# Rebalancing the expert-score phase: which engine computes the low parts, where the owner dots and gathers go, and moving the gate and GELU reloads to the sync queue

A Trainium2 kernel in raw Bass, reviewed for correctness before it was run.

## The reference

~~~python
import math
import jax, jax.numpy as jnp
from jax import lax
import numpy as np
D_MODEL = 1024
BATCH = 1
SEQ = 512
DEPTH = 1
CHUNK = 64
N_HEADS = D_MODEL // 128
HEAD_DIM = 64
ATT_W = N_HEADS * HEAD_DIM
Q_BLOCK = 128
CONV_C = D_MODEL // 2
CONV_K = 31
PEER_HEADS = 8
PEER_DK = 128
PEER_DHALF = PEER_DK // 2
N_KEYS = 128
N_EXPERTS = N_KEYS * N_KEYS
PEER_TOPK = 16
PEER_BLOCK = 128
ALPHA = (2.0 * DEPTH) ** 0.25
BETA = (8.0 * DEPTH) ** -0.25
LN_EPS = 1e-5
SPLIT_SIZES = (ATT_W, ATT_W, ATT_W, N_HEADS, CONV_C, CONV_C, D_MODEL, D_MODEL)
IN_WIDTH = int(sum(SPLIT_SIZES))
kernel_name = "hybrid_fox_conformer_peer_block"
def layer_norm(x, gain=None, bias=None):
    xf = x.astype(jnp.float32)
    mu = jnp.mean(xf, axis=-1, keepdims=True)
    var = jnp.mean(jnp.square(xf - mu), axis=-1, keepdims=True)
    y = (xf - mu) * lax.rsqrt(var + LN_EPS)
    if gain is not None:
        y = y * gain.astype(jnp.float32) + bias.astype(jnp.float32)
    return y.astype(x.dtype)
def modulate(x, shift, scale):
    return layer_norm(x) * (1.0 + scale) + shift
def fox_attention(q, k, v, logf):
    B, S, H, Dh = q.shape
    nblk = S // Q_BLOCK
    scale = 1.0 / math.sqrt(Dh)
    F = jnp.cumsum(logf.astype(jnp.float32), axis=1).transpose(0, 2, 1)
    qh = q.transpose(0, 2, 1, 3)
    kh = k.transpose(0, 2, 1, 3)
    vh = v.transpose(0, 2, 1, 3)
    qb = qh.reshape(B, H, nblk, Q_BLOCK, Dh).transpose(2, 0, 1, 3, 4)
    Fb = F.reshape(B, H, nblk, Q_BLOCK).transpose(2, 0, 1, 3)
    key_pos = jnp.arange(S)
    def one_block(args):
        qi, Fi, bi = args
        s = jnp.einsum('bhqd,bhkd->bhqk', qi, kh).astype(jnp.float32) * scale
        s = s + Fi[..., :, None] - F[..., None, :]
        q_pos = bi * Q_BLOCK + jnp.arange(Q_BLOCK)
        s = jnp.where(key_pos[None, :] <= q_pos[:, None], s, -jnp.inf)
        p = jax.nn.softmax(s, axis=-1).astype(vh.dtype)
        return jnp.einsum('bhqk,bhkd->bhqd', p, vh)
    o = lax.map(one_block, (qb, Fb, jnp.arange(nblk)))
    return o.transpose(1, 0, 3, 2, 4).reshape(B, S, H * Dh)
def causal_depthwise_conv(x, w, b):
    C = x.shape[-1]
    xp = jnp.pad(x, ((0, 0), (CONV_K - 1, 0), (0, 0)))
    y = lax.conv_general_dilated(xp, w[:, None, :].astype(x.dtype), window_strides=(1,),
                                 padding='VALID', dimension_numbers=('NWC', 'WIO', 'NWC'),
                                 feature_group_count=C)
    return y + b
def peer(h, w_q, sub_keys, u_tab, v_tab):
    B, S, D = h.shape
    T = B * S
    hf = h.reshape(T, D)
    q = (hf @ w_q).reshape(T, PEER_HEADS, 2, PEER_DHALF).astype(jnp.float32)
    scores = jnp.einsum('thpd,pnd->thpn', q, sub_keys.astype(jnp.float32))
    sv, si = lax.top_k(scores, PEER_TOPK)
    cand = (sv[:, :, 0, :, None] + sv[:, :, 1, None, :]).reshape(T, PEER_HEADS, PEER_TOPK * PEER_TOPK)
    cv, ci = lax.top_k(cand, PEER_TOPK)
    ia = ci // PEER_TOPK
    ib = ci % PEER_TOPK
    e_idx = (jnp.take_along_axis(si[:, :, 0], ia, axis=-1) * N_KEYS
             + jnp.take_along_axis(si[:, :, 1], ib, axis=-1))
    gates = jax.nn.softmax(cv, axis=-1)
    nb = T // PEER_BLOCK
    xb = hf.reshape(nb, PEER_BLOCK, D)
    eb = e_idx.reshape(nb, PEER_BLOCK, PEER_HEADS, PEER_TOPK)
    gb = gates.reshape(nb, PEER_BLOCK, PEER_HEADS, PEER_TOPK)
    def one_block(args):
        xi, ei, gi = args
        ue = jnp.take(u_tab, ei, axis=0)
        a = jnp.einsum('thkd,td->thk', ue, xi)
        wgt = (jax.nn.gelu(a.astype(jnp.float32)) * gi).astype(xi.dtype)
        ve = jnp.take(v_tab, ei, axis=0)
        return jnp.einsum('thk,thkd->td', wgt, ve)
    out = lax.map(one_block, (xb, eb, gb))
    return out.reshape(B, S, D)
def setup_inputs(seed: int = 0) -> dict:
    key = jax.random.key(seed)
    ks = jax.random.split(key, 24)
    f32 = jnp.float32
    nrm = lambda k, shp: jax.random.normal(k, shp, f32)
    L, D = DEPTH, D_MODEL
    return {
        "x": nrm(ks[0], (BATCH, SEQ, D)),
        "c": nrm(ks[1], (BATCH, D)),
        "w_mod": nrm(ks[2], (L, D, 6 * D)) * (0.5 * D ** -0.5),
        "b_mod": nrm(ks[3], (L, 6 * D)) * 0.02,
        "w_in": nrm(ks[4], (L, D, IN_WIDTH)) * D ** -0.5,
        "b_f": jax.random.uniform(ks[5], (L, N_HEADS), f32, 1.0, 5.0),
        "conv_w": nrm(ks[6], (L, CONV_K, CONV_C)) * CONV_K ** -0.5,
        "conv_b": nrm(ks[7], (L, CONV_C)) * 0.02,
        "conv_ln_g": 1.0 + 0.02 * nrm(ks[8], (L, CONV_C)),
        "conv_ln_b": 0.02 * nrm(ks[9], (L, CONV_C)),
        "w_attn_out": nrm(ks[10], (L, ATT_W, D)) * (ATT_W ** -0.5 * BETA),
        "w_conv_out": nrm(ks[11], (L, CONV_C, D)) * (CONV_C ** -0.5 * BETA),
        "w_out": nrm(ks[12], (L, D, D)) * (D ** -0.5 * BETA),
        "ln1_g": 1.0 + 0.02 * nrm(ks[13], (L, D)),
        "ln1_b": 0.02 * nrm(ks[14], (L, D)),
        "peer_wq": nrm(ks[15], (L, D, PEER_HEADS * PEER_DK)) * D ** -0.5,
        "peer_sub_keys": nrm(ks[16], (L, 2, N_KEYS, PEER_DHALF)) * PEER_DHALF ** -0.5,
        "peer_u": nrm(ks[17], (L, N_EXPERTS, D)) * D ** -0.5,
        "peer_v": nrm(ks[18], (L, N_EXPERTS, D)) * BETA,
        "ln2_g": 1.0 + 0.02 * nrm(ks[19], (L, D)),
        "ln2_b": 0.02 * nrm(ks[20], (L, D)),
    }
def reference(x, c, w_mod, b_mod, w_in, b_f, conv_w, conv_b, conv_ln_g, conv_ln_b,
              w_attn_out, w_conv_out, w_out, ln1_g, ln1_b, peer_wq, peer_sub_keys,
              peer_u, peer_v, ln2_g, ln2_b):
    B, S, D = x.shape
    offsets = [int(o) for o in np.cumsum(SPLIT_SIZES)[:-1]]
    for l in range(DEPTH):
        mod = (jax.nn.silu(c) @ w_mod[l] + b_mod[l])[:, None, :]
        sh1, sc1, g1, sh2, sc2, g2 = jnp.split(mod, 6, axis=-1)
        u = modulate(x, sh1, sc1)
        z = u @ w_in[l]
        q, k, v, f_logit, ca, cb, ga, gb = jnp.split(z, offsets, axis=-1)
        logf = jax.nn.log_sigmoid((f_logit + b_f[l]).astype(jnp.float32))
        attn = fox_attention(q.reshape(B, S, N_HEADS, HEAD_DIM),
                             k.reshape(B, S, N_HEADS, HEAD_DIM),
                             v.reshape(B, S, N_HEADS, HEAD_DIM), logf)
        y_a = attn @ w_attn_out[l]
        hconv = ca * jax.nn.sigmoid(cb)
        hconv = causal_depthwise_conv(hconv, conv_w[l], conv_b[l])
        hconv = jax.nn.silu(layer_norm(hconv, conv_ln_g[l], conv_ln_b[l]))
        y_b = hconv @ w_conv_out[l]
        merged = jax.nn.sigmoid(ga) * y_a + jax.nn.sigmoid(gb) * y_b
        out = merged @ w_out[l]
        x = layer_norm(ALPHA * x + (1.0 + g1) * out, ln1_g[l], ln1_b[l])
        u2 = modulate(x, sh2, sc2)
        y_p = peer(u2, peer_wq[l], peer_sub_keys[l], peer_u[l], peer_v[l])
        x = layer_norm(ALPHA * x + (1.0 + g2) * y_p, ln2_g[l], ln2_b[l])
    return x
_drawn_inputs = setup_inputs
def setup_inputs(seed=0):
    import zlib
    import numpy as np
    out = dict(_drawn_inputs(seed))
    spreads = {}
    factors = {'conv_b': 3.061, 'conv_ln_g': 3.967, 'conv_ln_b': 4.261, 'ln2_g': 2.835, 'ln2_b': 2.949}
    for name, (base, spread) in spreads.items():
        noise = np.random.default_rng([zlib.crc32(name.encode()), seed]).standard_normal(out[name].shape)
        drawn = base * np.exp(spread * noise) if base else spread * noise
        out[name] = __import__('jax').numpy.asarray(drawn.astype(out[name].dtype))
    for name, factor in factors.items():
        out[name] = (out[name] * factor).astype(out[name].dtype)
    return out
~~~

## The kernel before

This version passed the check below.

Parts that the change does not touch are left out, as marked.

~~~python
from contextlib import ExitStack
import concourse.bass as bass
from concourse import mybir
F32 = mybir.dt.float32
F32R = mybir.dt.float32r
I32 = mybir.dt.int32
U32 = mybir.dt.uint32
ALU = mybir.AluOpType
ACT = mybir.ActivationFunctionType
AX = mybir.AxisListType.X
P = 128
D = 1024
T = 512
KD = D // P
TT = T // P
HEADS = 8
DH = 64
AW = HEADS * DH
AT = AW // P
CC = 512
CT = CC // P
TAPS = 31
PH = 8
NK = 128
TOPK = 16
MODT = 6 * D // P
EPS = 1e-5
ALPHA = 2.0 ** 0.25
NEG = -3.0e38
HALF = D // 2
Q0, K0, F0, V0, C0, G0 = 0, 4, 8, 9, 13, 21
Y0, O0, W0, NBLK = 37, 45, 53, 61
RAW = 4
SPL = 3
STREAM = [("mod", 0), ("mod", 8), ("mod", 1), ("mod", 9), ("w", 0), ("mod", 2), ("w", 1), ("mod", 10), ("w", 2)]
# ... lines 36 to 41 left out
AT_STREAM = {e: s for s, e in enumerate(STREAM)}
RECTS = [(0, 1, 16), (1, 1, 8), (2, 2, 5), (4, 4, 3), (8, 8, 1)]
NCAND = sum(na * nb for _, na, nb in RECTS)
CH = NK
GR = 8
TD = TT - 1
TN = TD * P
TB = 32
NTB = TN // TB
TOK = 4
WIDE = 8
NBT = P // TOK
NG = CH // GR
SLOTS = PH * TOPK
RING = 8
QUAD = 32
PRE_S, PRE_L, FILL = 18, 16, 8
assert TT * PRE_S + TD * PRE_L + FILL == CH
PS = 8
VR = 4
DOT_S, DOT_G = 16, 8
DOT_GROUPS = 3
W_GROUP = DOT_GROUPS
V_GROUP = W_GROUP + 1
assert TD * (DOT_S + PRE_L) + FILL + DOT_G * DOT_GROUPS == SLOTS
def build(nc, x, cb, b_modc, w_modt, wblk, b_fc, conv_wc, conv_vec, keys_t, u_t, u_tab, v_tab, rows, out):
    with ExitStack() as ctx:
        KB = 1024
        base = (nc.sbuf_base + 31) // 32 * 32
        def sb(name, shape, dt, kb):
            return nc.alloc_sbuf_tensor_at(name, shape, dt, offset=base + int(kb * KB))
        def sem(name):
            return ctx.enter_context(nc.semaphore(name))
        bank = [ctx.enter_context(nc.psum_tensor(f"bank{i}", [P, 512], F32)) for i in range(8)]
        act_hi = sb("act_hi", [P, KD, T], F32R, 0)
        act_lo = sb("act_lo", [P, KD, T], F32R, 16)
        raw = sb("raw", [P, RAW, D], F32, 32)
        whi = sb("whi", [P, SPL, D], F32R, 48)
        wlo = sb("wlo", [P, SPL, D], F32R, 60)
        whi0 = sb("whi0", [P, D], F32R, 141)
        wlo0 = sb("wlo0", [P, D], F32R, 145)
        xres = sb("xres", [P, TT, D], F32, 72)
        prob = sb("prob", [P, 1280], F32, 72)
# ... lines 85 to 172 left out
        gates_dram = nc.dram_tensor("gates_by_key", [NTB, P, NK, TB], F32, kind="Internal").ap()
        gel_dram = nc.dram_tensor("gelu_ahead", [CH // 4, P, 4, TN], F32, kind="Internal").ap()
        x1_dram = nc.dram_tensor("x_after_first", [TT, P, D], F32, kind="Internal").ap()
# ... lines 176 to 284 left out
        class Chain:
            def __init__(self, eng, s):
                self.eng, self.s, self.n = eng, s, 0
            def link(self, ins):
                self.n += 1
                ins.then_inc(self.s, 1)
                self.eng.wait_ge(self.s, self.n)
        def need(eng, s, value):
            if value > 0:
                eng.wait_ge(s, value)
        def v_slot(n, last):
            if last and 8 <= n < 12:
                return vhi2[:, n - 8, :], vlo2[:, n - 8, :]
            return vhi[:, n % VR, :], vlo[:, n % VR, :]
        def v_before(n, last):
            if last and n >= 8:
                return n - 8 if n >= 12 else None
            return n - VR
        def w_parts(n):
            return (whi0, wlo0) if n == 0 else (whi[:, n % SPL, :], wlo[:, n % SPL, :])
        Y_BANK = (0, 2, 6, 4)
        PV_BANK = ((2, 3, 4), (0, 1, 5))
        TILES = list(range(V0)) + list(range(C0, Y0))
        z_bank = {n: (n % 3 if n < V0 else (n - C0) % 4 if n < G0 else (n - G0) % 3) for n in TILES}
        by_dve = [n for n in TILES if n == F0 or (C0 <= n < G0 and (n - C0) % 2 == 0)]
        by_act = [n for n in TILES if n not in by_dve]
        def z_wait(pe, n):
            last = [m for m in TILES if m < n and z_bank[m] == z_bank[n]]
            if last:
                m = last[-1]
                if m in by_dve:
                    pe.wait_ge(z_dve, by_dve.index(m) + 1)
                else:
                    pe.wait_ge(z_act, by_act.index(m) + 1)
        def tri(q):
            return P * q * (q + 1) // 2
        v_half = v_tab.rearrange("(c e) (h d) -> c h e d", e=P, h=2)
        def on_pool(c):
            return c > 3 and c % 3 == 2
        def low_before(c):
            theirs = sum(on_pool(i) for i in range(c))
            return c - theirs, theirs
        def dots_beside(c):
            n, c0 = 0, PRE_S
            for t in range(1, TT):
                n += min(max(0, c - c0 - 1 - (PRE_S - DOT_S)), DOT_S)
                c0 += PRE_S
                if t > 1:
                    n += min(max(0, c - c0 - 2), PRE_L)
                    c0 += PRE_L
            return n + min(max(0, c - c0 - 2), PRE_L + FILL)
        block = ctx.enter_context(nc.Block())
        @block.sync
        def _(sp):
            sp.dma_start(cs[:], cb.broadcast_to([P, D])).then_inc(c_in, 16)
            for s in range(RAW):
                sp.dma_start(raw[:, s, :], w_modt[STREAM[s][1]]).then_inc(raw_in[s], 16)
                sp.dma_start(xres[:, s, :], x[s * P:(s + 1) * P, :]).then_inc(x_in[s], 16)
            for dst, src in ((bmod[:], b_modc), (bf[:], b_fc), (convw[:], conv_wc), (convv[:], conv_vec)):
                sp.dma_start(dst, src).then_inc(small_in, 16)
            def stream(s):
                kind, n = STREAM[s]
                if s >= RAW:
                    sp.wait_ge(raw_free, s - RAW + 1)
                sp.dma_start(raw[:, s % RAW, :], w_modt[n] if kind == "mod" else wblk[n]).then_inc(raw_in[s % RAW], 16)
            s_f = AT_STREAM[("w", C0 + 2)]
            for s in range(RAW, s_f):
                stream(s)
            sp.wait_ge(f_ready, 1)
            for h in range(HEADS):
                sp.dma_start(qa[DH:DH + 1, h, :], frow[h:h + 1, 0, :]).then_inc(aug_in, 16)
                sp.dma_start(ka[DH + 1:DH + 2, h, :], frow[h:h + 1, 1, :]).then_inc(aug_in, 16)
            for s in range(s_f, len(STREAM)):
                stream(s)
            sp.wait_ge(const_r, 2)
# ... lines 360 to 362 left out
            def load_u(c):
                vector, pool_own = low_before(c - RAW + 1)
                need(sp, u_lo, vector)
                need(sp, u_lo_pool, pool_own)
                sp.dma_start(raw[:, c % RAW, :], u_t[c]).then_inc(u_in[c % RAW], 16)
            def load_v(g, k, half):
                n, c = half * GR + k, GR * g + k
                need(sp, v_lo, 16 * g + n - VR + 1)
                src = v_half[c, half]
                sp.dma_start(vraw[:, n % VR, :], src).then_inc(v_in[n % VR], 16)
            sp.wait_ge(raw_free, len(STREAM))
            def store_gel(m):
                sp.wait_ge(gel_r, 4 * m + 4)
                sp.dma_start(gel_dram[m], gelz[:, m % 2 * 4:m % 2 * 4 + 4, :]).then_inc(gel_out[m % 2], 16)
            for c in range(CH):
                load_u(c)
                if c % 4 == 3 and c > 3:
                    store_gel(c // 4 - 1)
            for i in range(2):
                sp.wait_ge(stage_out[i], 16 * (NTB // 2))
            for k in range(VR):
                load_v(0, k, 0)
            store_gel(CH // 4 - 1)
            def group(g):
                for k in range(GR):
                    if g > 0 or k >= VR:
                        load_v(g, k, 0)
                for k in range(GR):
                    load_v(g, k, 1)
            for g in range(NG - 2):
                group(g)
            sp.wait_ge(x1_out, 16)
            sp.dma_start(xfin[:, 0:TD, :], x1_dram[1:TT].rearrange("t p d -> p t d")).then_inc(x1_in, 16)
            sp.dma_start(xfin[:, TD, :], x1_dram[0]).then_inc(x1_in, 16)
            group(NG - 2)
            for k in range(GR):
                load_v(NG - 1, k, 0)
            sp.wait_ge(w_mul, CH)
            for i in range(2):
                sp.dma_start(rows2[:, 1 + i, :], rows[2 + i:3 + i].broadcast_to([P, D])).then_inc(fin_in, 16)
            for k in range(GR):
                load_v(NG - 1, k, 1)
            for i, t in enumerate((TD, 0, 1)):
                sp.wait_ge(y_p, i + 1)
                r = (t + 1) % TT * P
                sp.dma_start(out[r:r + P, :], xfin[:, t, :]).then_inc(y_out, 16)
            for half in range(2):
                sp.wait_ge(y_r, half + 1)
                cut = slice(half * HALF, (half + 1) * HALF)
                sp.dma_start(out[TD * P:TT * P, cut], xfin[:, TD - 1, cut]).then_inc(y_out, 16)
            sp.wait_ge(y_out, 16 * (TT + 1))
        @block.gpsimd
        def _(pool):
            ch = Chain(pool, pch)
            ch.link(nc.gpsimd.memset(ident[:], 0.0))
            ch.link(nc.gpsimd.affine_select(out=ident[:], in_=ident[:], compare_op=ALU.not_equal, fill=1.0,
                                            base=0, pattern=[[-1, P]], channel_multiplier=1))
            nc.gpsimd.iota(iota[:], pattern=[[1, NK]], base=0, channel_multiplier=0,
                           allow_small_or_imprecise_dtypes=True)
            nc.gpsimd.memset(consts[:], 1.0 / CC)
            ch.link(nc.gpsimd.memset(hc[:, :, 0:TAPS - 1], 0.0))
            ch.link(nc.gpsimd.memset(qa[DH:DH + 2, :, :], 1.0))
            nc.gpsimd.memset(ka[DH:DH + 2, :, :], 1.0).then_inc(const_r, 1)
            pool.wait_ge(const_r, 1)
            pool.wait_ge(xa_r, 2)
            ch.link(nc.gpsimd.memset(mask[:], 0.0))
            nc.gpsimd.affine_select(out=mask[:], in_=mask[:], compare_op=ALU.is_ge, fill=NEG,
                                    base=T - P, pattern=[[-1, T]], channel_multiplier=1).then_inc(mask_r, 1)
            i = CT - 1
            pool.wait_ge(small_in, 64)
            pool.wait_ge(hc_r, CT)
            pool.wait_ge(aug_in, 16 * 2 * HEADS)
            ch.link(nc.gpsimd.tensor_scalar(conv[:, i, :], hc[:, i, 0:T], convw[:, i, 0:1], convv[:, 0, i:i + 1],
                                            ALU.mult, ALU.add))
            for k in range(1, TAPS):
                ch.link(nc.gpsimd.tensor_scalar(ptmp[:], hc[:, i, k:k + T], convw[:, i, k:k + 1], None, ALU.mult))
                ch.link(nc.gpsimd.tensor_tensor(conv[:, i, :], conv[:, i, :], ptmp[:], ALU.add))
            pool.nop().then_inc(conv_p, 1)
            pool.wait_ge(o_mm, HEADS)
            for t in range(TT):
                pool.dma_start(xres[:, t, :], x[t * P:(t + 1) * P, :]).then_inc(x_again, 16)
            for i in range(2):
                pool.dma_start(rows1[:, 1 + i, :], rows[i:i + 1].broadcast_to([P, D])).then_inc(row_in, 16)
            pool.wait_ge(blk_mm, O0)
            nc.gpsimd.memset(keys[:], 0.0).then_inc(const_r, 1)
            def gain_bias(dst, src, rows_of, t):
                ch.link(nc.gpsimd.tensor_tensor(src[:, t, :], src[:, t, :], rows_of[:, 1, :], ALU.mult))
                return nc.gpsimd.tensor_tensor(dst[:, t, :], src[:, t, :], rows_of[:, 2, :], ALU.add)
            pool.wait_ge(row_in, 32)
            for i, t in enumerate((3, 2)):
                pool.wait_ge(xa_r, 3 + i)
                gain_bias(xres, outg, rows1, t).then_inc(x1_p, 1)
            pool.wait_ge(x1_p, 2)
            pool.wait_ge(x1_r, 2)
            pool.dma_start(x1_dram.rearrange("t p d -> p t d"), xres[:]).then_inc(x1_out, 16)
            def gather(j):
                if j == 0:
                    pool.wait_ge(sel_r, 1)
                need(pool, dot_r, j - RING + 1)
                pool.indirect_dma_start(
                    out=ring[:, j % RING, :], out_offset=None, in_=u_tab,
                    in_offset=bass.IndirectOffsetOnAxis(ap=idxN[:, j:j + 1], axis=0)).then_inc(ug_in[j % RING], 16)
            issued = 0
            for c in range(CH):
                if on_pool(c):
                    pool.wait_ge(u_hi, c + 1)
                    nc.gpsimd.tensor_tensor(wlo[:, c % SPL, :], raw[:, c % RAW, :], whi[:, c % SPL, :].bitcast(F32),
                                            ALU.subtract).then_inc(u_lo_pool, 1)
                while c >= PRE_S + 4 and issued < min(SLOTS, dots_beside(c) + RING):
                    gather(issued)
                    issued += 1
            for j in range(issued, SLOTS):
                gather(j)
            pool.wait_ge(selT_sb, 1)
            for n in range(P):
                tok = n % 4 * QUAD + n // 4
                if n < RING:
                    pool.wait_ge(dot_r, SLOTS - RING + n + 1)
                else:
                    pool.wait_ge(quad_mm, (n - RING) // 4 + 1)
                pool.indirect_dma_start(
                    out=ring[:, n % RING, :], out_offset=None, in_=v_tab,
                    in_offset=bass.IndirectOffsetOnAxis(ap=idxT[:, tok:tok + 1], axis=0)).then_inc(vg_in[n % RING], 16)
            pool.wait_ge(fin_in, 32)
            for i, t in enumerate((TD, 0, 1)):
                pool.wait_ge(xa_r, 6 + i + 1)
                nc.gpsimd.tensor_tensor(xfin[:, t, :], acc[:, t, :], rows2[:, 2, :], ALU.add).then_inc(y_p, 1)
        @block.scalar
        def _(act):
            ch = Chain(act, ach)
            def hi(n):
                s = AT_STREAM[("w", n)]
                act.wait_ge(raw_in[s % RAW], 16 * (s // RAW + 1))
                need(act, blk_mm, n - SPL + 1 if n > SPL else 0)
                nc.scalar.activation(w_parts(n)[0][:, :], raw[:, s % RAW, :], ACT.Copy).then_inc(blk_hi, 1)
            def root(done, ts=slice(0, TT)):
                act.wait_ge(var_r, done)
                nc.scalar.activation(sq[:, 1, ts], sq[:, 0, ts], ACT.Sqrt).then_inc(dev_r, 1)
            def modulated(sh, sc, first, biased):
                for kd in range(KD):
                    act.wait_ge(mod_r, biased + (kd if first == 0 else 0) + 1)
                    act.wait_ge(xT_mm, first + kd + 1)
                    nc.scalar.activation(uraw[:, kd, :], bank[kd][:, :], ACT.Identity,
# ... lines 506 to 633 left out
            def part_u(c):
                act.wait_ge(u_in[c % RAW], 16 * (c // RAW + 1))
                need(act, u_mm, c - SPL + 1)
                nc.scalar.activation(whi[:, c % SPL, :], raw[:, c % RAW, :], ACT.Copy).then_inc(u_hi, 1)
            def gelu(c):
                m = c // 4
                act.wait_ge(u_mm, c + 1)
                if c % 4 == 0 and m > 1:
                    act.wait_ge(gel_out[m % 2], 16 * (m // 2))
                nc.scalar.activation(gelz[:, c % PS, :], bank[c % 2][:, 0:TN], ACT.Gelu_apprx_tanh).then_inc(gel_r, 1)
            def ahead(c):
                if c:
                    gelu(c - 1)
                if c + 2 < CH:
                    part_u(c + 2)
            def gates(t, b):
# ... lines 650 to 652 left out
                if t0 == 0 and blk > 1:
                    act.wait_ge(stage_out[s], 16 * (blk // 2))
                act.wait_ge(gt_mm, n + 1)
                nc.scalar.activation(stage[:, s, :, t0:t0 + TOK].rearrange("p i t -> p t i"),
                                     bank[2 + b % 2][:, :].rearrange("p (t i) -> p t i", t=TOK),
                                     ACT.Copy).then_inc(gt_sb, 1)
                if t0 == TB - TOK:
                    act.wait_ge(gt_sb, n + 1)
                    act.dma_start(gates_dram[blk], stage[:, s]).then_inc(stage_out[s], 16)
            def selecting(t, c0):
                for j in range(PRE_S):
                    ahead(c0 + j)
                    if j == 12:
                        act.wait_ge(gate_sub, t + 1)
                        nc.scalar.activation(sel[:, 1, :, :], cv[:], ACT.Exp).then_inc(gate_exp, 1)
            def laying(t, c0):
                for b in range(NBT):
                    if b % 2 == 0:
                        ahead(c0 + b // 2)
                    gates(t, b)
            part_u(0)
            part_u(1)
            selecting(0, 0)
            c0 = PRE_S
            for t in range(1, TT):
                selecting(t, c0)
                c0 += PRE_S
                if t > 1:
                    laying(t - 1, c0)
                    c0 += PRE_L
            laying(TT - 1, c0)
            def load_g(q):
                need(act, w_mul, 4 * q - 4)
                act.dma_start(gring[:, q % 2], gates_dram[:, :, 4 * q:4 * q + 4, :].rearrange("b p i t -> p b i t")
                              ).then_inc(g_in[q % 2], 16)
            def load_back(pr):
                m = pr // 2
                need(act, w_mul, 2 * pr - 4)
                act.wait_ge(gel_out[m % 2], 16 * (m // 2 + 1))
                act.dma_start(gback[:, pr % 3], gel_dram[m, :, 2 * (pr % 2):2 * (pr % 2) + 2, :]
                              ).then_inc(back_in[pr % 3], 16)
            def part_w(c, k):
                act.wait_ge(w_mul, c + 1)
                nc.scalar.activation(eh[:, k, :], wf[:, k % 2, :], ACT.Copy).then_inc(w_hi, 1)
                if c % 4 == 3 and c // 4 + 2 < CH // 4:
                    load_g(c // 4 + 2)
                if c % 2 == 1 and c // 2 + 3 < CH // 2:
                    load_back(c // 2 + 3)
            def part_v(g, n, last=False):
                act.wait_ge(v_in[n % VR], 16 * (4 * g + n // VR + 1))
                before = v_before(n, last)
                if before is not None:
                    need(act, v_mm, 16 * g + before + 1)
                hi_slot, _ = v_slot(n, last)
                nc.scalar.activation(hi_slot, vraw[:, n % VR, :], ACT.Copy).then_inc(v_hi, 1)
            for i in range(2):
                act.wait_ge(stage_out[i], 16 * (NTB // 2))
            for i in range(2):
                load_g(i)
            for i in range(3):
                load_back(i)
            for j in range(FILL):
                ahead(CH - FILL + j)
                if j >= 4:
                    part_w(j - 4, j - 4)
                if j >= 5:
                    part_v(0, j - 5)
            gelu(CH - 1)
            def group(g, last=False):
                for k in range(GR):
                    if k == 0:
                        part_w(GR * g + GR - 1, GR - 1)
                    part_v(g, k + 3, last)
                    if g == W_GROUP and k == 0:
                        act.wait_ge(dot_r, SLOTS)
                        nc.scalar.activation(own_a[:], own_a[:], ACT.Gelu_apprx_tanh).then_inc(own_gel, 1)
                for k in range(GR):
                    if k + 11 < 16:
                        part_v(g, k + 11, last)
                    elif not last:
                        part_v(g + 1, k - 5)
                    if k and not last:
# ... lines 735 to 746 left out
        def _(dve):
            ch = Chain(dve, dch)
            link = ch.link
            done = [0]
            def until(n):
                while done[0] <= AT_STREAM[("w", n)]:
                    entry()
            def entry():
                s = done[0]
                kind, n = STREAM[s]
                dve.wait_ge(raw_in[s % RAW], 16 * (s // RAW + 1))
                if kind == "mod":
                    nc.vector.scalar_tensor_tensor(out=raw[:, s % RAW, :], in0=raw[:, s % RAW, :], scalar=1.0,
                                                   in1=cs[:], op0=ALU.mult, op1=ALU.mult,
                                                   accum_out=modc[:, n:n + 1]).then_inc(raw_free, 1)
                else:
                    dve.wait_ge(blk_hi, n + 1)
                    high, low = w_parts(n)
                    nc.vector.tensor_tensor(low[:, :], raw[:, s % RAW, :], high[:, :].bitcast(F32),
                                            ALU.subtract).then_inc(raw_free, 1)
                done[0] += 1
            def bn(src, t, i):
# ... lines 769 to 798 left out
            def low_part(kd, before):
                dve.wait_ge(a_hi, before + kd + 1)
                nc.vector.tensor_tensor(act_lo[:, kd, :], uraw[:, kd, :], act_hi[:, kd, :].bitcast(F32),
                                        ALU.subtract).then_inc(a_lo, 1)
            def bias(m, n, one):
                link(nc.vector.tensor_tensor(modc[:, m:m + n], modc[:, m:m + n], bmod[:, m:m + n], ALU.add))
# ... lines 805 to 818 left out
            for kd in range(KD + 1):
                if kd < KD:
                    while done[0] <= AT_STREAM[("mod", 8 + kd)]:
                        entry()
                    dve.wait_ge(raw_free, done[0])
                    both = modc[:, kd:kd + 9:8]
                    nc.vector.tensor_tensor(both, both, bmod[:, kd:kd + 9:8], ALU.add).then_inc(mod_r, 1)
# ... lines 826 to 870 left out
            DC = CT - 1
# ... lines 872 to 882 left out
            def att_part(i):
                dve.wait_ge(part_hi, i + 1)
                nc.vector.tensor_tensor(att_lo[:, i, :], attT[:, i, :], att_hi[:, i, :].bitcast(F32),
                                        ALU.subtract).then_inc(part_lo, 1)
            dve.wait_ge(mask_r, 1)
            dve.wait_ge(hc_r, CT)
# ... lines 889 to 919 left out
            dve.wait_ge(conv_p, 1)
            dve.wait_ge(conv_d, len(taps))
            dve.wait_ge(conv_mm, 1)
            for i in range(CT):
                nc.vector.tensor_tensor(conv[:, i, :], conv[:, i, :], bank[4][:, :], ALU.subtract).then_inc(conv_c, 1)
            merge(0, ga, Y0)
            until(Y0 + 3)
# ... lines 927 to 937 left out
            for i in range(CT):
                dve.wait_ge(part_hi, AT + i + 1)
                nc.vector.tensor_tensor(cvn_lo[:, i, :], conv[:, i, :], cvn_hi[:, i, :].bitcast(F32),
                                        ALU.subtract).then_inc(part_lo, 1)
            merge(2, ga, Y0 + 2)
            until(Y0 + 5)
# ... lines 944 to 946 left out
            for j in range(4):
# ... lines 948 to 953 left out
                for r in range(2):
                    m = 2 * j + r
                    dve.wait_ge(a_hi, KD + m + 1)
                    nc.vector.tensor_tensor(act_lo[:, m, :], ga[:, m, :], act_hi[:, m, :].bitcast(F32),
                                            ALU.subtract).then_inc(a_lo, 1)
            def gate_row(dst, banks, n):
                dve.wait_ge(g_mm, n)
# ... lines 961 to 1024 left out
            until(NBLK - 1)
            def low_u(c):
                if on_pool(c):
                    return
                dve.wait_ge(u_hi, c + 1)
                nc.vector.tensor_tensor(wlo[:, c % SPL, :], raw[:, c % RAW, :],
                                        whi[:, c % SPL, :].bitcast(F32), ALU.subtract).then_inc(u_lo, 1)
            def dot(j):
                dve.wait_ge(ug_in[j % RING], 16 * (j // RING + 1))
                nc.vector.scalar_tensor_tensor(out=ring[:, j % RING, :], in0=ring[:, j % RING, :], scalar=1.0,
                                               in1=x2s[:], op0=ALU.mult, op1=ALU.mult,
                                               accum_out=own_a[:, j:j + 1]).then_inc(dot_r, 1)
            dots = iter(range(SLOTS))
            def best(lists, top, idx, spare, between, free=None):
                for o, v in zip(top, lists):
                    last = nc.vector.max(o[:, 0:8], v)
                link(last)
                between()
# ... lines 1043 to 1048 left out
                if free is not None:
                    nc.vector.nop().then_inc(free, 1)
                between()
                for o, w in zip(top, spare):
                    last = nc.vector.max(o[:, 8:16], w)
                link(last)
                between()
                for o, w, i in zip(top, spare, idx):
                    last = nc.vector.max_index(i[:, 8:16], o[:, 8:16], w)
                link(last)
                between()
            both = [(h, s) for h in range(PH) for s in range(2)]
            heads = range(PH)
            def select(t, c0):
                split = [0]
                def ahead():
                    if split[0] < PRE_S:
                        low_u(c0 + split[0] + 2)
                        split[0] += 1
                        if t and split[0] > PRE_S - DOT_S:
                            dot(next(dots))
                ahead()
                dve.wait_ge(sc_mm, t + 1)
                best([bank[4 + h // 2][:, (h % 2) * 256 + s * NK:(h % 2) * 256 + (s + 1) * NK] for h, s in both],
                     [sv[:, h, s, :] for h, s in both], [si[:, h, s, :] for h, s in both],
                     [sc2[:, 2 * h + s, :] for h, s in both], ahead, sc_read)
                link(nc.vector.tensor_copy(sif[:], si[:]))
                link(nc.vector.tensor_scalar(sif[:, :, 0, :], sif[:, :, 0, :], float(NK), None, ALU.mult))
                for src, dst in ((sv, cand), (sif, ecand)):
                    off = 0
                    for a, na, nb in RECTS:
                        shape = [P, PH, na, nb]
                        last = nc.vector.tensor_tensor(
                            dst[:, :, off:off + na * nb].rearrange("p h (a b) -> p h a b", b=nb),
                            src[:, :, 0, a:a + na].unsqueeze(3).broadcast_to(shape),
                            src[:, :, 1, 0:nb].unsqueeze(2).broadcast_to(shape), ALU.add)
                        off += na * nb
                link(last)
                ahead()
                best([cand[:, h, :] for h in heads], [cv[:, h, :] for h in heads],
                     [pos[:, h, :] for h in heads], [cand2[:, h, :] for h in heads], lambda: None)
                ahead()
                nc.vector.tensor_copy(posf[:], pos[:])
                link(nc.vector.tensor_copy(gsum[:, 1, :], cv[:, :, 0]))
                nc.vector.tensor_tensor(cv[:], cv[:], gsum[:, 1, :].unsqueeze(2).broadcast_to([P, PH, TOPK]),
                                        ALU.subtract).then_inc(gate_sub, 1)
                def compare(h):
                    shape = [P, TOPK, NCAND]
                    nc.vector.tensor_tensor(eq[:, h % 2], posf[:, h, :].unsqueeze(2).broadcast_to(shape),
                                            iota[:, 0:NCAND].unsqueeze(1).broadcast_to(shape),
                                            ALU.is_equal).then_inc(eq_r, 1)
                def numbered(h):
                    dve.wait_ge(eq_r, 8 * t + (h + 1))
                    nc.vector.tensor_tensor(eq[:, h % 2], eq[:, h % 2],
                                            ecand[:, h, :].unsqueeze(1).broadcast_to([P, TOPK, NCAND]),
                                            ALU.mult).then_inc(eqm_r, 1)
                compare(0)
                compare(1)
                numbered(0)
                for h in heads:
                    ahead()
                    if h + 1 < PH:
                        numbered(h + 1)
# ... lines 1112 to 1117 left out
                link(nc.vector.reciprocal(gsum[:, 1, :], gsum[:, 0, :]))
                to = sel[:, 1, :, :] if t else own_g[:].rearrange("p (h k) -> p h k", k=TOPK)
                last = nc.vector.tensor_tensor(to, sel[:, 1, :, :],
                                               gsum[:, 1, :].unsqueeze(2).broadcast_to([P, PH, TOPK]), ALU.mult)
                if t == 0:
                    last = nc.vector.tensor_copy(idxN[:].rearrange("p (h k) -> p h k", k=TOPK), sel[:, 0, :, :])
                last.then_inc(sel_r, 1)
                while split[0] < PRE_S:
                    ahead()
            def transposed(t):
                dve.wait_ge(selT_mm, t + 1)
# ... lines 1129 to 1172 left out
            def weigh(g, k):
                c = GR * g + k
                q, pr = c // 4, c // 2
                dve.wait_ge(back_in[pr % 3], 16 * (pr // 3 + 1))
                dve.wait_ge(g_in[q % 2], 16 * (q // 2 + 1))
                need(dve, v_mm, 16 * g + k - 7)
                need(dve, w_lo, c - 1)
                nc.vector.tensor_tensor(wf[:, k % 2, :].rearrange("p (b t) -> p b t", t=TB),
                                        gback[:, pr % 3, c % 2, :].rearrange("p (b t) -> p b t", t=TB),
                                        gring[:, q % 2, :, c % 4, :], ALU.mult).then_inc(w_mul, 1)
            def low_w(g, k):
                dve.wait_ge(w_hi, GR * g + k + 1)
                nc.vector.tensor_tensor(el[:, k, :], wf[:, k % 2, :], eh[:, k, :].bitcast(F32),
                                        ALU.subtract).then_inc(w_lo, 1)
            def low_v(g, n, last=False):
                dve.wait_ge(v_hi, 16 * g + n + 1)
                hi_slot, lo_slot = v_slot(n, last)
                nc.vector.tensor_tensor(lo_slot, vraw[:, n % VR, :], hi_slot.bitcast(F32),
                                        ALU.subtract).then_inc(v_lo, 1)
            def wait_sum(g, half, t):
                if t < TD - 1 or (g == NG - 1 and half == 1):
# ... lines 1194 to 1228 left out
            def group(g, first=False, last=False):
                for k in range(GR):
# ... lines 1231 to 1236 left out
                    if last and k == 0:
                        dve.wait_ge(w_mul, CH)
                        diagonals(dg2, 40)
                    if last and k == 3:
# ... lines 1241 to 1259 left out
                for k in range(GR):
# ... lines 1261 to 1268 left out
                    if g == W_GROUP and k == 0:
                        for i in range(2):
                            dve.wait_ge(gel_out[i], 16 * (CH // 8))
                        nc.vector.tensor_tensor(eye[:], iota[:, 0:QUAD].unsqueeze(2).broadcast_to([P, QUAD, QUAD]),
                                                iota[:, 0:QUAD].unsqueeze(1).broadcast_to([P, QUAD, QUAD]),
# ... lines 1274 to 1288 left out
            for j in range(FILL):
# ... lines 1290 to 1292 left out
                if j == 4:
                    for i in range(2):
                        dve.wait_ge(stage_out[i], 16 * (NTB // 2))
                if j >= 4:
                    weigh(0, j - 4)
# ... lines 1298 to 1313 left out
        def _(pe):
# ... lines 1315 to 1319 left out
            def transposes(again):
                for ts in ((0, 1), (2, 3)):
                    for t in ts:
                        if not again:
                            pe.wait_ge(*((xn_r, 1) if t < 2 else (xa_r, t - 1)))
                        elif t % 2 == 0:
                            pe.wait_ge(xn_r, t // 2 + 2)
# ... lines 1327 to 1423 left out
            def branch_block(n, j, src_hi, src_lo, first):
# ... lines 1425 to 1431 left out
                last.then_inc(blk_mm, 1)
            pe.wait_ge(z_act, len(by_act))
            branch_block(Y0, 0, att_hi, att_lo, 0)
            pe.wait_ge(conv_p, 1)
# ... lines 1436 to 1477 left out
            for h in range(2, PH):
                pe.wait_ge(z_act, len(by_act) + h - 1)
                tile(W0 + h, bank[h % 2][:, :])
            pe.wait_ge(small_in, 96)
            pe.wait_ge(z_act, len(by_act) + PH)
            def first_product(c, kds=range(KD)):
                if kds[0] == 0:
                    if on_pool(c):
                        pe.wait_ge(u_lo_pool, low_before(c + 1)[1])
                    else:
                        pe.wait_ge(u_lo, low_before(c + 1)[0])
# ... lines 1489 to 1511 left out
            def token_gates(t, b):
# ... lines 1513 to 1522 left out
                last.then_inc(gt_mm, 1)
            def selecting(t, c0):
                for j in range(PRE_S):
                    first_product(c0 + j)
# ... lines 1527 to 1547 left out
            def second_product(g, k, half):
# ... lines 1549 to 1551 left out
                if g == 0 and k == 0 and half == 1:
                    pe.wait_ge(gel_r, CH)
                for t in range(TD):
                    if k == 0:
# ... lines 1556 to 1562 left out
            def quad(i):
                if i == 0:
                    pe.wait_ge(wz_r, 4)
                for j in range(4):
                    n = 4 * i + j
                    pe.wait_ge(vg_in[n % RING], 16 * (n // RING + 1))
                for half in range(2):
                    for j in range(4):
# ... lines 1571 to 1606 left out
def kernel(**inputs):
# ... lines 1608 to 1644 left out
    for name, arr in arrays.items():
        arr = np.ascontiguousarray(arr)
        feeds[f"in_{name}_dram"] = arr
        args.append(nc.dram_tensor(f"in_{name}_dram", arr.shape, _mybir.dt.from_np(arr.dtype), kind="ExternalInput").ap())
    args.append(nc.dram_tensor("out_0_dram", (T, D), F32, kind="ExternalOutput").ap())
# ... lines 1650 to 1653 left out
~~~

## The change

While the vector engine runs its top-k searches, the pool engine now computes the low parts of the streamed expert chunks, at the steps listed in `SEARCHING`. The vector engine keeps the other low parts, and its dots with gathered rows move into the later steps through the per-step table `DOT_S`. The pool engine walks the same schedule and keeps its gathers up to `RING` ahead of the dots. The `load_g` and `load_back` reloads move from the scalar queue to the sync queue.

~~~diff
--- before.py
+++ after.py
@@ -58,13 +58,15 @@
 PRE_S, PRE_L, FILL = 18, 16, 8
 assert TT * PRE_S + TD * PRE_L + FILL == CH
 PS = 8
 VR = 4
-DOT_S, DOT_G = 16, 8
+DOT_S = (0,) * 6 + (1, 1, 0, 0) + (2, 2, 2, 2, 2, 2, 1, 1)
+DOT_G = 8
 DOT_GROUPS = 3
+SEARCHING = (0, 1, 2, 3, 4, 5, 8, 9)
 W_GROUP = DOT_GROUPS
 V_GROUP = W_GROUP + 1
-assert TD * (DOT_S + PRE_L) + FILL + DOT_G * DOT_GROUPS == SLOTS
+assert len(DOT_S) == PRE_S and TD * (sum(DOT_S) + PRE_L) + FILL + DOT_G * DOT_GROUPS == SLOTS
 def build(nc, x, cb, b_modc, w_modt, wblk, b_fc, conv_wc, conv_vec, keys_t, u_t, u_tab, v_tab, rows, out):
     with ExitStack() as ctx:
         KB = 1024
         base = (nc.sbuf_base + 31) // 32 * 32
@@ -318,22 +320,14 @@
                     pe.wait_ge(z_act, by_act.index(m) + 1)
         def tri(q):
             return P * q * (q + 1) // 2
         v_half = v_tab.rearrange("(c e) (h d) -> c h e d", e=P, h=2)
+        S_AT = (0, PRE_S, 2 * PRE_S, 3 * PRE_S + PRE_L)
         def on_pool(c):
-            return c > 3 and c % 3 == 2
+            return any(c - c0 - 2 in SEARCHING for c0 in S_AT)
         def low_before(c):
             theirs = sum(on_pool(i) for i in range(c))
             return c - theirs, theirs
-        def dots_beside(c):
-            n, c0 = 0, PRE_S
-            for t in range(1, TT):
-                n += min(max(0, c - c0 - 1 - (PRE_S - DOT_S)), DOT_S)
-                c0 += PRE_S
-                if t > 1:
-                    n += min(max(0, c - c0 - 2), PRE_L)
-                    c0 += PRE_L
-            return n + min(max(0, c - c0 - 2), PRE_L + FILL)
         block = ctx.enter_context(nc.Block())
         @block.sync
         def _(sp):
             sp.dma_start(cs[:], cb.broadcast_to([P, D])).then_inc(c_in, 16)
@@ -377,17 +371,36 @@
             for c in range(CH):
                 load_u(c)
                 if c % 4 == 3 and c > 3:
                     store_gel(c // 4 - 1)
+            def load_g(q):
+                need(sp, w_mul, 4 * q - 4)
+                sp.dma_start(gring[:, q % 2], gates_dram[:, :, 4 * q:4 * q + 4, :].rearrange("b p i t -> p b i t")
+                             ).then_inc(g_in[q % 2], 16)
+            def load_back(pr):
+                m = pr // 2
+                need(sp, w_mul, 2 * pr - 4)
+                sp.wait_ge(gel_out[m % 2], 16 * (m // 2 + 1))
+                sp.dma_start(gback[:, pr % 3], gel_dram[m, :, 2 * (pr % 2):2 * (pr % 2) + 2, :]
+                             ).then_inc(back_in[pr % 3], 16)
             for i in range(2):
                 sp.wait_ge(stage_out[i], 16 * (NTB // 2))
+            for i in range(3):
+                load_back(i)
+            for i in range(2):
+                load_g(i)
             for k in range(VR):
                 load_v(0, k, 0)
             store_gel(CH // 4 - 1)
             def group(g):
                 for k in range(GR):
                     if g > 0 or k >= VR:
                         load_v(g, k, 0)
+                    pr = (GR * g + k) // 2 - 1
+                    if k % 2 == 0 and 3 <= pr + 3 < CH // 2 and pr >= 0:
+                        load_back(pr + 3)
+                    if k % 4 == 0 and pr > 0 and pr // 2 + 2 < CH // 4:
+                        load_g(pr // 2 + 2)
                 for k in range(GR):
                     load_v(g, k, 1)
             for g in range(NG - 2):
                 group(g)
@@ -396,8 +409,13 @@
             sp.dma_start(xfin[:, TD, :], x1_dram[0]).then_inc(x1_in, 16)
             group(NG - 2)
             for k in range(GR):
                 load_v(NG - 1, k, 0)
+                pr = (CH - GR + k) // 2 - 1
+                if k % 2 == 0 and pr + 3 < CH // 2:
+                    load_back(pr + 3)
+                if k == 0:
+                    load_g(CH // 4 - 1)
             sp.wait_ge(w_mul, CH)
             for i in range(2):
                 sp.dma_start(rows2[:, 1 + i, :], rows[2 + i:3 + i].broadcast_to([P, D])).then_inc(fin_in, 16)
             for k in range(GR):
@@ -461,17 +479,29 @@
                 need(pool, dot_r, j - RING + 1)
                 pool.indirect_dma_start(
                     out=ring[:, j % RING, :], out_offset=None, in_=u_tab,
                     in_offset=bass.IndirectOffsetOnAxis(ap=idxN[:, j:j + 1], axis=0)).then_inc(ug_in[j % RING], 16)
+            def low_u(c):
+                pool.wait_ge(u_hi, c + 1)
+                nc.gpsimd.tensor_tensor(wlo[:, c % SPL, :], raw[:, c % RAW, :], whi[:, c % SPL, :].bitcast(F32),
+                                        ALU.subtract).then_inc(u_lo_pool, 1)
             issued = 0
-            for c in range(CH):
-                if on_pool(c):
-                    pool.wait_ge(u_hi, c + 1)
-                    nc.gpsimd.tensor_tensor(wlo[:, c % SPL, :], raw[:, c % RAW, :], whi[:, c % SPL, :].bitcast(F32),
-                                            ALU.subtract).then_inc(u_lo_pool, 1)
-                while c >= PRE_S + 4 and issued < min(SLOTS, dots_beside(c) + RING):
-                    gather(issued)
-                    issued += 1
+            done = 0
+            def selecting(t):
+                nonlocal issued, done
+                for i in range(PRE_S):
+                    if i in SEARCHING:
+                        low_u(S_AT[t] + i + 2)
+                    while t and issued < done + RING:
+                        gather(issued)
+                        issued += 1
+                    if t:
+                        done += DOT_S[i]
+            selecting(0)
+            for t in range(1, TT):
+                selecting(t)
+                if t > 1:
+                    done += PRE_L
             for j in range(issued, SLOTS):
                 gather(j)
             pool.wait_ge(selT_sb, 1)
             for n in range(P):
@@ -680,40 +710,23 @@
                 if t > 1:
                     laying(t - 1, c0)
                     c0 += PRE_L
             laying(TT - 1, c0)
-            def load_g(q):
-                need(act, w_mul, 4 * q - 4)
-                act.dma_start(gring[:, q % 2], gates_dram[:, :, 4 * q:4 * q + 4, :].rearrange("b p i t -> p b i t")
-                              ).then_inc(g_in[q % 2], 16)
-            def load_back(pr):
-                m = pr // 2
-                need(act, w_mul, 2 * pr - 4)
-                act.wait_ge(gel_out[m % 2], 16 * (m // 2 + 1))
-                act.dma_start(gback[:, pr % 3], gel_dram[m, :, 2 * (pr % 2):2 * (pr % 2) + 2, :]
-                              ).then_inc(back_in[pr % 3], 16)
             def part_w(c, k):
                 act.wait_ge(w_mul, c + 1)
                 nc.scalar.activation(eh[:, k, :], wf[:, k % 2, :], ACT.Copy).then_inc(w_hi, 1)
-                if c % 4 == 3 and c // 4 + 2 < CH // 4:
-                    load_g(c // 4 + 2)
-                if c % 2 == 1 and c // 2 + 3 < CH // 2:
-                    load_back(c // 2 + 3)
             def part_v(g, n, last=False):
                 act.wait_ge(v_in[n % VR], 16 * (4 * g + n // VR + 1))
                 before = v_before(n, last)
                 if before is not None:
                     need(act, v_mm, 16 * g + before + 1)
                 hi_slot, _ = v_slot(n, last)
                 nc.scalar.activation(hi_slot, vraw[:, n % VR, :], ACT.Copy).then_inc(v_hi, 1)
-            for i in range(2):
-                act.wait_ge(stage_out[i], 16 * (NTB // 2))
-            for i in range(2):
-                load_g(i)
-            for i in range(3):
-                load_back(i)
             for j in range(FILL):
                 ahead(CH - FILL + j)
+                if j == 4:
+                    for i in range(2):
+                        act.wait_ge(stage_out[i], 16 * (NTB // 2))
                 if j >= 4:
                     part_w(j - 4, j - 4)
                 if j >= 5:
                     part_v(0, j - 5)
@@ -1063,11 +1076,11 @@
                 split = [0]
                 def ahead():
                     if split[0] < PRE_S:
                         low_u(c0 + split[0] + 2)
+                        for _ in range(DOT_S[split[0]] if t else 0):
+                            dot(next(dots))
                         split[0] += 1
-                        if t and split[0] > PRE_S - DOT_S:
-                            dot(next(dots))
                 ahead()
                 dve.wait_ge(sc_mm, t + 1)
                 best([bank[4 + h // 2][:, (h % 2) * 256 + s * NK:(h % 2) * 256 + (s + 1) * NK] for h, s in both],
                      [sv[:, h, s, :] for h, s in both], [si[:, h, s, :] for h, s in both],
@@ -1083,12 +1096,14 @@
                             src[:, :, 0, a:a + na].unsqueeze(3).broadcast_to(shape),
                             src[:, :, 1, 0:nb].unsqueeze(2).broadcast_to(shape), ALU.add)
                         off += na * nb
                 link(last)
-                ahead()
+                while split[0] < 8:
+                    ahead()
                 best([cand[:, h, :] for h in heads], [cv[:, h, :] for h in heads],
                      [pos[:, h, :] for h in heads], [cand2[:, h, :] for h in heads], lambda: None)
-                ahead()
+                while split[0] < 10:
+                    ahead()
                 nc.vector.tensor_copy(posf[:], pos[:])
                 link(nc.vector.tensor_copy(gsum[:, 1, :], cv[:, :, 0]))
                 nc.vector.tensor_tensor(cv[:], cv[:], gsum[:, 1, :].unsqueeze(2).broadcast_to([P, PH, TOPK]),
                                         ALU.subtract).then_inc(gate_sub, 1)
~~~

## The check

The check is the build for the chip, then a run in the instruction-level simulator with its race detector on. The run must end, and the outputs must be finite and agree with the reference within bounds. The ways it can end:

A. it passes
B. a data race: two accesses to the same memory (SBUF, PSUM or DRAM) that nothing orders, a PSUM bank conflict among them
C. a semaphore race: a wait that different increments can meet, or an increment or clear that is not ordered with a wait and can change what the wait sees
D. deadlock or hang: instructions wait on each other for ever, whether the build finds the cycle, the simulator stops, or the run times out
E. NaN or inf turns up in an output or on the way
F. wrong values: finite, but they differ from the reference by more than the check allows
G. a read of memory that was never written or still holds another tile's data, or an access out of bounds
H. the build refuses the kernel: no space, an operand or instruction that the hardware rules do not allow, or a check of the builder such as low-precision accumulation
I. the chip stops the program with an error

## The review, before the run

**Counts.** `DOT_S` has 18 entries that sum to 16, so the assert holds: 3·(16+16)+8+24 = 128. `S_AT` = (0, 18, 36, 70) matches the running `c0`. The Pool chunks are 2–7, 10, 11, then 20–25, 28, 29, then 38–43, 46, 47, then 72–77, 80, 81. Each appears once, in rising order.

**`wlo`, `whi`, `raw`.** Pool waits for `u_hi >= c + 1`. That follows Act's `need(act, u_mm, c - SPL + 1)`, so the `wlo` slot is free. Chunks 2 and 3 are new to Pool but follow the last block products through Act. `load_u` and `first_product` take both counts from `low_before`, which uses the same `on_pool`. `u_lo` and `u_lo_pool` have one producer each. Safe.

**Reloads on SP.** `load_back` covers pairs 3–63 and `load_g` covers quarters 2–31, each once. The waits `2 * pr - 4` and `4 * q - 4` free the right slots. Safe.

**`ahead()` on DVE.** With the `while split[0] < 8` and `< 10` loops, all 18 steps run. In `select`, each dot lies fewer than `RING` past `done`, so its gather can be issued in time.

**Ring and gathers over the laying phase: the place that deserves the least trust.** Each engine has its own in-order stream, so the position of `gather` relative to `low_u` matters.

- DVE order is select(1), select(2), laying(1) from c0 = 54, select(3) from 70. Laying(1) holds dots 32–47. The removed `dots_beside` counted about one dot per chunk there (`c - c0 - 2`).
- In Pool's `selecting(2)`, `done` is 31 at the last step, so `issued` stops at 39 (gathers 0–38). Then `done` becomes 32, and `done += PRE_L` makes it 48. No gather is issued at that point.
- `selecting(3)`, i = 0, runs `low_u(S_AT[t] + i + 2)` = `low_u(72)` first. The `while t and issued < done + RING` loop that would issue gather 39 comes after it.
- `low_u(72)` waits for `u_hi >= 73`. Act issues `part_u(72)` in `ahead(70)`, after `gelu(69)`, and both need `u_mm >= 70`. So PE must finish chunk 69.
- Chunks 54–71 are not on Pool, so PE needs DVE's low parts for 64–69, which DVE computes inside laying(1).
- DVE can do dots 32–38 and then reaches dot 39: `dve.wait_ge(ug_in[j % RING], ...)`, slot 7, value 80. Only gather 39 can supply that.

With one low part and one dot per laying step, DVE stops after `low_u(63)`. PE stops at `first_product(64)`. Act stops in `ahead(65)` with `u_hi` = 67. Pool waits for 73. Pool waits for Act, Act for PE, PE for DVE, and DVE for Pool. SP stalls behind them in `load_u`.

The hidden DVE laying body cannot open the cycle. In the version that passed, Pool's `low_u(65)` came after gathers that needed `dots_beside(64)` = 40 dots. So dot 39 must precede any DVE work that needs chunk 65's product, and `low_u(69)` is such work: it needs `u_hi >= 70`, hence `u_mm >= 67`. Chunk 69 therefore still lies behind dot 39.

The old Pool loop avoided this because it went through every `c` and issued gathers during laying as well. The new one has no step between selecting(2) and `low_u(72)`. Issuing gathers up to the new `done` straight after `done += PRE_L` would break the cycle. Those gathers wait for at most 48 dots, and DVE can finish those without chunk 72.

**Other transitions.** Between selecting(1) and selecting(2) there is no laying, and `low_u(38)` needs no missing gather. After selecting(3) Pool has no low parts left, so its final gather loop drains. The stall is only at t = 3.

**Numerics.** The same subtraction on another engine and reordered independent work; no shapes or dtypes change. No earlier race, uninitialised read or build refusal was found before the stall.

Chances: A 3, B 1, C 0.5, D 94, E 0.3, F 0.5, G 0.3, H 0.3, I 0.1.

Forecast: D.

## The result

The version deadlocked.

~~~text
DeadlockException: Deadlock detected!
simulate(): machine quiescent with 21 timeline(s) still parked — deadlock:
  core 0 I-13617: parked on SemWait { wait: SyncWait { sync_type: semaphore, id: 182, ant_name: Some("one_r"), wait_mode: sem_ge_imm, wait_value: Some(10), wait_reg: None }, receive_overhead_ns: 12 }
  core 0 I-1968: parked on SemWait { wait: SyncWait { sync_type: semaphore, id: 218, ant_name: Some("u_hi"), wait_mode: sem_ge_imm, wait_value: Some(73), wait_reg: None }, receive_overhead_ns: 35 }
  core 0 I-1971: parked on DeviceAcquire { device: Engine { engine: Pool, component: WAIT_STAGE }, role: OTHER, parts: DeviceParts { mask: 65535, mode: 0 } }
  core 0 I-3814: parked on SemWait { wait: SyncWait { sync_type: semaphore, id: 183, ant_name: Some("gt_mm"), wait_mode: sem_ge_imm, wait_value: Some(19), wait_reg: None }, receive_overhead_ns: 8 }
  core 0 I-3816: parked on DeviceAcquire { device: Engine { engine: Activation, component: WAIT_STAGE }, role: OTHER, parts: DeviceParts { mask: 65535, mode: 0 } }
  core 0 I-3818: parked on DeviceAcquire { device: Engine { engine: Activation, component: WAIT_STAGE }, role: OTHER, parts: DeviceParts { mask: 65535, mode: 0 } }
  core 0 I-3820: parked on DeviceAcquire { device: Engine { engine: Activation, component: WAIT_STAGE }, role: OTHER, parts: DeviceParts { mask: 65535, mode: 0 } }
  core 0 I-610: parked on SemWait { wait: SyncWait { sync_type: semaphore, id: 222, ant_name: Some("gel_r"), wait_mode: sem_ge_imm, wait_value: Some(64), wait_reg: None }, receive_overhead_ns: 0 }
  core 0 I-7264: parked on SemWait { wait: SyncWait { sync_type: semaphore, id: 199, ant_name: Some("ug_in7"), wait_mode: sem_ge_imm, wait_value: Some(80), wait_reg: None }, receive_overhead_ns: 7 }
  core 0 I-7266: parked on DeviceAcquire { device: Engine { engine: DVE, component: WAIT_STAGE }, role: OTHER, parts: DeviceParts { mask: 65535, mode: 0 } }
  core 0 I-7268: parked on DeviceAcquire { device: Engine { engine: DVE, component: WAIT_STAGE }, role: OTHER, parts: DeviceParts { mask: 65535, mode: 0 } }
  core 0 I-7269: parked on DeviceAcquire { device: Engine { engine: DVE, component: WAIT_STAGE }, role: OTHER, parts: DeviceParts { mask: 65535, mode: 0 } }
  core 0 I-7271: parked on DeviceAcquire { device: Engine { engine: DVE, component: WAIT_STAGE }, role: OTHER, parts: DeviceParts { mask: 65535, mode: 0 } }
  core 0 I-7273: parked on DeviceAcquire { device: Engine { engine: DVE, component: WAIT_STAGE }, role: OTHER, parts: DeviceParts { mask: 65535, mode: 0 } }
[cut]
~~~

## The repair

A later version passed the same check. Against the failing version:

~~~diff
--- before.py
+++ after.py
@@ -495,18 +495,21 @@
                         gather(issued)
                         issued += 1
                     if t:
                         done += DOT_S[i]
             selecting(0)
             for t in range(1, TT):
                 selecting(t)
                 if t > 1:
                     done += PRE_L
+                    while issued < done + RING:
+                        gather(issued)
+                        issued += 1
             for j in range(issued, SLOTS):
                 gather(j)
             pool.wait_ge(selT_sb, 1)
             for n in range(P):
                 tok = n % 4 * QUAD + n // 4
                 if n < RING:
                     pool.wait_ge(dot_r, SLOTS - RING + n + 1)
                 else:
                     pool.wait_ge(quad_mm, (n - RING) // 4 + 1)
~~~

## Why

**The fault.** Pool's new schedule has no gather step for the laying phase that follows `selecting(2)`. These lines of Pool's stream leave it out:

- `for t in range(1, TT):`
- `selecting(t)`
- `if t > 1:` / `done += PRE_L`

The counter `done` advances over laying(1), but nothing is issued there. The next Pool work is step 0 of `selecting(3)`. There `low_u(S_AT[t] + i + 2)` stands before `while t and issued < done + RING:`.

**The count.** After `selecting(1)`, `done` is 16. In the last step of `selecting(2)` the loop sees `done` = 31 and stops with `issued` = 39, so gathers 0–38 exist. `done` then becomes 32, and 48 after `done += PRE_L`. Laying(1) consumes dots 32–47, so dot 39 needs gather 39.

- Dot 39 waits on `ug_in[39 % 8]` for 16·(39 // 8 + 1) = 80. The tool shows `ug_in7` with wait value 80.
- Pool is at `low_u(70 + 0 + 2)`, which waits `u_hi >= 73`. The tool shows `u_hi` with wait value 73.

**Order and cycle.** In Pool's code the wait for `u_hi >= 73` comes first and gather 39 after it. By the dot counts, dot 39 lies in DVE's laying(1), whose body is left out, before everything of select(3).

- Pool waits for Act's `part_u(72)`, which is issued in `ahead(70)`. That comes after all of laying(1) on Act.
- Act is parked earlier, on `gt_mm >= 19`, inside laying(1). PE raises `gt_mm` in `token_gates`.
- A further instruction waits on `one_r >= 10`. The other four engines are accounted for, so this should be PE.
- The producer of `one_r` is in lines left out. A DVE stopped at dot 39 is the natural holder.
- DVE waits for gather 39, which Pool has not reached.

SP is a bystander. Its wait on `gel_r >= 64` is `store_gel(15)`, issued at c = 67. `load_u(67)` precedes it and needed every low part below chunk 64, so DVE had finished `low_u(63)`. By the printed Act code, the stop at gate 18 comes after `gelu(62)`, which leaves `gel_r` at 63.

**The repair.** The inner `while issued < done + RING: gather(issued)` after `done += PRE_L` issues gathers 39–55 before `low_u(72)`. Gather j still waits `need(pool, dot_r, j - RING + 1)`, so no ring slot is overwritten early. Gather 55 needs 48 dots, and all 48 lie in DVE's stream before select(3). Pool can therefore reach `low_u(72)`. The order of work changes and no wait is weakened, so this cures the fault. The repaired version passed.

After `selecting(3)` the added loop only issues some gathers that `for j in range(issued, SLOTS)` would issue next anyway, so that trip is not part of the cure.

The reloads moved to SP, the `DOT_S` table, the `SEARCHING` list and the new `while split[0] < 8` loops are all unchanged in the passing version. None needed mending.

**Not settled.** The bodies of DVE's laying and PE's `token_gates` are left out. The exact link between `one_r` and dot 39 is inferred, and the list of parked instructions is cut.

## On a chip

The same hang is to be expected on a chip, though this was not run there. By the code, gather 39 sits in Pool's own stream behind a wait that can only be met after that gather. The Trainium skill, under Debugging Trainium Hangs, lists an unsatisfiable set of semaphore waits as a cause of hangs, which show up as an execution timeout.

## The review in hindsight

The review was right. The deciding step was to fix `issued` at 39 at the end of `selecting(2)`, see that `done += PRE_L` issues nothing, and put `low_u(72)` ahead of gather 39. Both predicted waits, `u_hi` at 73 and `ug_in7` at 80, appear in the tool's list, and the proposed change is the one the repair makes.

The stopping points of PE, Act and SP were wrong. The review said "PE stops at `first_product(64)`. Act stops in `ahead(65)` with `u_hi` = 67." The run shows Act parked on `gt_mm >= 19`, and what is probably PE on `one_r >= 10`. The review also put SP in `load_u`, but SP was parked on `gel_r >= 64`, which is `store_gel(15)`.

The printed Act code shows the waits that were passed over, though what holds PE back at gate 18 is in lines left out. `laying` calls `gates(t, b)` on every trip, each with `act.wait_ge(gt_mm, n + 1)`, and `ahead` only on even b. `ahead(65)` is due at b = 22. Gate 18 comes right after `ahead(63)`, so `u_hi` stood at 66. The review followed the chunk products and the dots but left out the gate work interleaved with them. The cycle is the same either way.

## What to carry to other kernels

When an engine's loop over every step is rewritten as a loop over phases, check that each phase in which another engine consumes still has its issue step on the producer. Advancing a counter for a phase does not issue the work. For each blocking wait in the new stream, count what the engine has issued before it, and compare that with what the others must consume before that wait can be met. Where a lookahead queue shares an in-order stream with compute, check how far the queue is topped up before any wait that belongs to the next phase, and check that the top-up itself waits for nothing that lies behind that wait.
